# A change to a kernel

A Trainium2 kernel in raw Bass. Each change is traced through the code before it is run; then its result is given, and at the end why.

## The inputs

From the reference program:

~~~python
D_MODEL = 1024
BATCH = 1
SEQ = 1024
DEPTH = 1
CHUNK = 64
CONV_DIM = 512
CONV_WIDTH = 31
SB_HEADS = 8
SB_HEAD_DIM = 64
SB_DIM = SB_HEADS * SB_HEAD_DIM
Q_BLOCK = 128
N_BRANCH = 2
PEER_HEADS = 8
PEER_KEY_DIM = 256
PEER_HALF = PEER_KEY_DIM // 2
N_KEYS = 128
N_EXPERTS = N_KEYS * N_KEYS
PEER_TOPK = 16
TOKEN_BLOCK = 128
LN_EPS = 1e-5
DEEPNORM_ALPHA = (2.0 * DEPTH) ** 0.25
DEEPNORM_BETA = (8.0 * DEPTH) ** -0.25
COL_CONV = 0
COL_Q = COL_CONV + 2 * CONV_DIM
COL_K = COL_Q + SB_DIM
COL_V = COL_K + SB_DIM
COL_GATE = COL_V + SB_DIM
IN_COLS = COL_GATE + N_BRANCH * D_MODEL
kernel_name = "hybrid_conv_stickbreak_peer_deepnorm"
_drawn_inputs = setup_inputs
def setup_inputs(seed: int = 0) -> dict:
    key = jax.random.key(seed)
    ks = jax.random.split(key, 24)
    L, D = DEPTH, D_MODEL
    f32 = jnp.float32
    nrm = lambda k, shape, s: jax.random.normal(k, shape, f32) * s
    x = jax.random.normal(ks[0], (BATCH, SEQ, D), f32)
    w_in = nrm(ks[1], (L, D, IN_COLS), D ** -0.5)
    col_scale = jnp.ones((IN_COLS,), f32).at[COL_V:COL_GATE].set(DEEPNORM_BETA)
    w_in = w_in * col_scale
    b_in = nrm(ks[2], (L, IN_COLS), 0.02)
    conv_w_dw = nrm(ks[3], (L, CONV_WIDTH, CONV_DIM), CONV_WIDTH ** -0.5)
    conv_b_dw = nrm(ks[4], (L, CONV_DIM), 0.02)
    conv_ln_g = 1.0 + nrm(ks[5], (L, CONV_DIM), 0.02)
    conv_ln_b = nrm(ks[6], (L, CONV_DIM), 0.02)
    conv_w_pw2 = nrm(ks[7], (L, CONV_DIM, D), DEEPNORM_BETA * CONV_DIM ** -0.5)
    conv_b_pw2 = nrm(ks[8], (L, D), 0.02)
    sb_w_o = nrm(ks[9], (L, SB_DIM, D), DEEPNORM_BETA * SB_DIM ** -0.5)
    w_out = nrm(ks[10], (L, D, D), DEEPNORM_BETA * D ** -0.5)
    b_out = nrm(ks[11], (L, D), 0.02)
    ln1_g = 1.0 + nrm(ks[12], (L, D), 0.02)
    ln1_b = nrm(ks[13], (L, D), 0.02)
    peer_w_q = nrm(ks[14], (L, D, PEER_HEADS * PEER_KEY_DIM), D ** -0.5)
    peer_keys_1 = nrm(ks[15], (L, PEER_HEADS, N_KEYS, PEER_HALF), PEER_HALF ** -0.5)
    peer_keys_2 = nrm(ks[16], (L, PEER_HEADS, N_KEYS, PEER_HALF), PEER_HALF ** -0.5)
    peer_u = nrm(ks[17], (L, N_EXPERTS, D), D ** -0.5)
    peer_v = nrm(ks[18], (L, N_EXPERTS, D), DEEPNORM_BETA)
    ln2_g = 1.0 + nrm(ks[19], (L, D), 0.02)
    ln2_b = nrm(ks[20], (L, D), 0.02)
    return {"x": x, "w_in": w_in, "b_in": b_in,
            "conv_w_dw": conv_w_dw, "conv_b_dw": conv_b_dw,
            "conv_ln_g": conv_ln_g, "conv_ln_b": conv_ln_b,
            "conv_w_pw2": conv_w_pw2, "conv_b_pw2": conv_b_pw2,
            "sb_w_o": sb_w_o, "w_out": w_out, "b_out": b_out,
            "ln1_g": ln1_g, "ln1_b": ln1_b,
            "peer_w_q": peer_w_q, "peer_keys_1": peer_keys_1, "peer_keys_2": peer_keys_2,
            "peer_u": peer_u, "peer_v": peer_v,
            "ln2_g": ln2_g, "ln2_b": ln2_b}
def setup_inputs(seed=0):
    import zlib
    import numpy as np
    out = dict(_drawn_inputs(seed))
    spreads = {}
    factors = {'b_in': 3.204,
     'conv_b_dw': 3.484,
     'conv_ln_g': 4.199,
     'conv_ln_b': 4.323,
     'conv_b_pw2': 2.834,
     'ln2_g': 2.836,
     'ln2_b': 2.949}
    for name, (base, spread) in spreads.items():
        noise = np.random.default_rng([zlib.crc32(name.encode()), seed]).standard_normal(out[name].shape)
        drawn = base * np.exp(spread * noise) if base else spread * noise
        out[name] = __import__('jax').numpy.asarray(drawn.astype(out[name].dtype))
    for name, factor in factors.items():
        out[name] = (out[name] * factor).astype(out[name].dtype)
    return out
~~~

## The kernel

This version passes the check below. Parts that the changes do not touch are left out, as marked.

~~~python
import math
from contextlib import ExitStack
import concourse.bass as bass
from concourse import mybir
F32 = mybir.dt.float32
F32R = mybir.dt.float32r
BF16 = mybir.dt.bfloat16
U32 = mybir.dt.uint32
ALU = mybir.AluOpType
ACT = mybir.ActivationFunctionType
AX_X = mybir.AxisListType.X
P = 128
D = 1024
S = 1024
KD = D // P
NB = S // P
HALF = 512
CONV = 512
CC = CONV // P
TAPS = 31
PAD = TAPS - 1
HEADS = 8
DH = 64
PAIRS = HEADS // 2
PH = 8
NKEY = 128
TOPK = 16
# ... lines 28 to 31 left out
DIAGS = 4
START = 1
KB = 256
C_A, C_G, C_Q, C_K = 0, CC, 2 * CC, 3 * CC
C_GA, C_GB, C_PW = 4 * CC, 4 * CC + KD, 4 * CC + 2 * KD
C_CB = 4 * CC + 3 * KD
C_LG, C_LB = C_CB + CC, C_CB + 2 * CC
C_CW = C_CB + 3 * CC
N_COLS = C_CW + CC * TAPS
class Steps:
    def __init__(self, eng, sem, base=0, started=None):
        self.eng, self.sem, self.base, self.n, self.started = eng, sem, base, 0, started
    def link(self, ins):
        ins.then_inc(self.sem, 1)
        self.n += 1
        if self.started is None:
            self.eng.wait_ge(self.sem, self.base + self.n)
        else:
            wait_alone(self.eng, self.sem, self.base + self.n, self.started)
def wait_alone(eng, sem, value, started):
# ... lines 52 to 74 stand in the diff
    with ctx:
        def sem(name):
            return ctx.enter_context(nc.semaphore(name))
        LOW, HIGH = 128, 205
        def overlay(name, first, last, dt):
            with ExitStack() as below:
                if first:
                    below.enter_context(nc.sbuf_tensor(name + "_below", [P, first * KB], F32))
                return below.enter_context(nc.sbuf_tensor(name, [P, (last - first) * KB], dt))
        arena_low = overlay("arena_low", 0, LOW, F32)
        arena_high = overlay("arena_high", LOW, HIGH, F32)
# ... lines 86 to 89 left out
        ctx.enter_context(nc.sbuf_tensor("arenas", [P, HIGH * KB], F32))
        def at(kib, *shape):
            n = math.prod(shape)
            arena, first = (arena_low, 0) if kib < LOW else (arena_high, LOW)
            flat = arena[:, int((kib - first) * KB):int((kib - first) * KB) + n]
            if len(shape) == 1:
                return flat
            if len(shape) == 2:
                return flat.rearrange("p (a b) -> p a b", b=shape[1])
            return flat.rearrange("p (a b c) -> p a b c", b=shape[1], c=shape[2])
# ... lines 100 to 102 left out
        qT = at(32, PAIRS, S)
        kT = at(48, PAIRS, S)
        v_sb = at(128, NB, HALF)
        gate_tmp = at(48, 2, 2, HALF)
        w_v = at(112, KD, HALF)
        attT = qT
        conv = at(96, CC, S)
        conv_in = at(20, S + PAD)
# ... lines 111 to 116 left out
        w_lo_r = w_bytes[:, 4 * D:12 * D].rearrange("p (a b) -> p a b", b=4 * D)
        w1_hi_r = w1_hi_bytes[:, :].rearrange("p (j a b) -> p j a b", a=KD, b=P)
        w1_lo_r = w_bytes[:, 4 * D:8 * D].rearrange("p (j a b) -> p j a b", a=KD, b=P)
        wv_lo_r = w_bytes[:, 0:4 * D].rearrange("p (a b) -> p a b", b=HALF)
        wv_hi_r = w_bytes[:, 8 * D:12 * D].rearrange("p (a b) -> p a b", b=HALF)
        def split_products(out, w_pair, x_pair, first, last):
            (w_hi, w_lo), (x_hi, x_lo) = w_pair, x_pair
            nc.tensor.matmul(out, w_hi, x_hi, start=first, stop=False)
            nc.tensor.matmul(out, w_hi, x_lo, start=False, stop=False)
# ... lines 126 to 140 stand in the diff
        x_in = at(104, D)
        ln1_g_bc = at(36, D)
        ln1_b_bc = at(40, D)
        keysT = at(197, PH, 2, NKEY)
        x1T = at(32, KD, P)
        ln2_g_bc = at(36, D)
        ln2_b_bc = at(40, D)
        pre2 = at(44, D)
# ... lines 149 to 159 left out
        def small(name, shape, dt=F32):
            return ctx.enter_context(nc.sbuf_tensor(name, [P] + shape, dt))
        cols = small("cols", [N_COLS])
# ... lines 163 to 184 left out
        ps = ctx.enter_context(nc.psum_tensor("ps", [P, 8, HALF], F32))
        ps_flat = ps[:, :, :].rearrange("p a b -> p (a b)")
        xT_in = [sem(f"xT_in{k}") for k in range(KD)]
        cols_in = sem("cols_in")
        w_in = [sem(f"w_in{j}") for j in range(4)]
# ... lines 190 to 193 left out
        v_done = sem("v_done")
        qb_ready = sem("qb_ready")
        conv_step = sem("conv_step")
        conv_done = sem("conv_done")
        pad_ready = sem("pad_ready")
        consts = sem("consts")
        pool_step = sem("pool_step")
# ... lines 201 to 206 left out
        var_done = sem("var_done")
        std_done = sem("std_done")
        rstd_done = sem("rstd_done")
# ... lines 210 to 224 stand in the diff
        gates_done = sem("gates_done")
        x_rounded = sem("x_rounded")
        x_split = sem("x_split")
# ... lines 228 to 240 left out
        wout_done = sem("wout_done")
        pre_read = sem("pre_read")
# ... lines 243 to 245 left out
        x1_ready = sem("x1_ready")
# ... lines 247 to 254 left out
        q_ready = sem("q_ready")
# ... lines 256 to 280 left out
        def _(sp_eng):
# ... lines 282 to 304 left out
            sp_eng.dma_start(w_out[:, 0:CC, :], w_out_d[:, 0:CC, :]).then_inc(wout_in[0], 16)
            sp_eng.dma_start(w_out[:, CC:KD, :], w_out_d[:, CC:KD, :]).then_inc(wout_in[1], 16)
# ... lines 307 to 312 left out
            with sp_eng.Fori(0, PH - 1) as h:
                sp_eng.wait_ge(q_psum, h + 1)
                sp_eng.dma_start(w_q[:, PH - 1, :, :], w_q_d[:, h + 1, :, :]).then_inc(wq_in, 16)
                sp_eng.wait_ge(x1_ready, START + h + 1)
                sp_eng.dma_start(x_in, x_d[bass.ds((h + 1) * P, P), :]).then_inc(x_loaded, 16)
            sp_eng.wait_ge(wout_done, START + NB)
# ... lines 319 to 321 left out
            sp_eng.wait_ge(x1_ready, START + NB)
# ... lines 323 to 326 left out
            with sp_eng.Fori(0, NB) as b:
                sp_eng.wait_ge(out_ready, b + 1)
                sp_eng.dma_start(out_d[bass.ds(b * P, P), :], pre2).then_inc(stored, 16)
            sp_eng.wait_ge(stored, 16 * START + 16 * NB)
# ... lines 331 to 349 stand in the diff
                nc.gpsimd.tensor_tensor(w1_lo_r[:, j, :, :], w_ring[:, j, :, :], w1_hi_r[:, j, :, :].bitcast(F32),
                                        ALU.subtract).then_inc(w1_split, 1)
            with pool.Fori(1, CC) as it:
                for j in range(4):
                    wait_alone(pool, w1_rounded, it * 4 + j + 1, consts)
                    nc.gpsimd.tensor_tensor(w1_lo_r[:, j, :, :], w_ring[:, j, :, :], w1_hi_r[:, j, :, :].bitcast(F32),
                                            ALU.subtract).then_inc(w1_split, 1)
            for k in range(KD):
# ... lines 358 to 375 stand in the diff
                               pattern=[[-1, P]], channel_multiplier=1).then_inc(consts, 1)
            with pool.Fori(0, NB * PH) as t:
                wait_alone(pool, idx_ready, START + t + 1, consts)
                for s in range(TOPK):
                    if s % RING == 0:
                        pool.tensor_copy(idx_now[:, s:s + RING],
                                         idx_f[:, s:s + RING]).then_inc(idx_copied, 1)
                        wait_alone(pool, idx_copied, START + t * 2 + (s // RING + 1), consts)
                    wait_alone(pool, expert_used[s % RING], START + t * 2 + s // RING, consts)
                    pool.indirect_dma_start(
                        out=ring[:, s % RING, :], out_offset=None, in_=uv_d,
                        in_offset=bass.IndirectOffsetOnAxis(ap=idx_now[:, s:s + 1], axis=0),
# ... lines 388 to 394 stand in the diff
                    pe.wait_ge(psum_read[j], START + it)
                    for k in range(KD):
                        if j == 0:
                            pe.wait_ge(x_split, k + 1)
                        for h in range(2):
                            cs = slice(h * HALF, (h + 1) * HALF)
                            last = split_products(ps[:, 2 * j + h, :], (w1_hi_r[:, j, k, :], w1_lo_r[:, j, k, :]),
                                                  (x_hi_r[:, k, cs], x_lo_r[:, k, cs]), k == 0, k == KD - 1)
                    last.then_inc(proj_done, 1)
            pe.wait_ge(wv_in, 16)
            pe.wait_ge(bv_in, 16)
            def value_block(b):
# ... lines 407 to 410 left out
                for k in range(KD):
# ... lines 412 to 414 left out
                    last = split_products(ps[:, j, :], (x_hi_r[:, k, ts], x_lo_r[:, k, ts]),
                                          (wv_hi_r[:, k, :], wv_lo_r[:, k, :]), False, k == KD - 1)
                last.then_inc(v_done, 1)
            for j in range(4):
                pe.wait_ge(psum_read[j], START + CC)
            for b in range(6):
                value_block(b)
            pe.wait_ge(conv_done, START + CC)
            for h in range(2):
                for c in range(CC):
                    last = nc.tensor.matmul(ps[:, 4 + h, :], mean_w, conv[:, c, h * HALF:(h + 1) * HALF],
                                            start=(c == 0), stop=(c == CC - 1))
            last.then_inc(mean_done, 1)
            value_block(6)
            for c in range(CC):
                pe.wait_ge(squared, c + 1)
                for h in range(2):
                    last = nc.tensor.matmul(ps[:, 6 + h, :], mean_w, conv_sq[:, c, h * HALF:(h + 1) * HALF],
                                            start=(c == 0), stop=(c == CC - 1))
            last.then_inc(var_done, 1)
            value_block(7)
            pe.wait_ge(centred, CC)
# ... lines 437 to 496 stand in the diff
                for j in range(2):
                    pe.wait_ge(wmix_in[j], (i + 1) * 16)
                    for h in range(2):
                        cs = slice(h * HALF, (h + 1) * HALF)
                        pe.wait_ge(mixed[h], START + i * 2 + j)
                        for g in range(2):
                            if h == 0:
                                pe.wait_ge(w_split, i * 4 + (j * 2 + g + 1))
                            for k in range(KD):
                                ws = slice(g * D + k * P, g * D + (k + 1) * P)
                                last = split_products(ps[:, 4 * h + g, :], (w_hi_r[:, j, ws], w_lo_r[:, 1 - j, ws]),
                                                      (x_hi_r[:, k, cs], x_lo_r[:, k, cs]), k == 0, k == KD - 1)
                        last.then_inc(gates_done, 1)
                        for y, src in ((0, conv), (1, attT)):
                            for k in range(CC):
                                o = 2 * D + y * HALF + k * P
                                last = nc.tensor.matmul(ps[:, 4 * h + 2 + y, :], w_mix[:, 1 - j, o:o + P],
                                                        src[:, k, cs], start=(k == 0), stop=(k == CC - 1))
                        last.then_inc(branch_done, 1)
            def wout_mm(b, k0, k1):
                if k0 == 0:
                    wait_alone(pe, blk_staged, b + 1, consts)
                    pe.wait_ge(pre_read, START + b)
                for k in range(k0, k1):
                    for h in range(2):
                        last = nc.tensor.matmul(ps[:, 6 + h, :], mix_blk[:, k, :],
                                                w_out[:, k, h * HALF:(h + 1) * HALF],
                                                start=(k == 0), stop=(k == KD - 1))
                if k1 == KD:
                    last.then_inc(wout_done, 1)
            def transposes(b):
                pe.wait_ge(x1_ready, START + b + 1)
                pe.wait_ge(x1T_ready, b)
                for k in range(KD):
                    last = nc.tensor.transpose(ps_flat[:, k * P:(k + 1) * P], x1[:, b, k * P:(k + 1) * P], ident)
                last.then_inc(x1T_psum, 1)
            def queries(r, place):
                pe.wait_ge(q_ready, START + r)
                for k in range(KD):
                    last = nc.tensor.matmul(ps[:, 2, 0:2 * P], x1T[:, k, :], w_q[:, place, k, :],
# ... lines 537 to 560 left out
            def clear_y(b):
                if b >= 2:
                    pe.wait_ge(y_read, START + b - 1)
                for h in range(2):
                    nc.tensor.matmul(ps[:, y_bank(b) + h, :], zeros[:, 0:P], zeros[:, :], start=True, stop=True,
                                     skip_group_check=True)
# ... lines 567 to 599 left out
                pe.wait_ge(mixed[h], START + KD)
            pe.wait_ge(wout_in[0], 16)
# ... lines 602 to 608 stand in the diff
            pe.wait_ge(x1T_ready, 1)
            queries(0, PH - 1)
# ... lines 611 to 613 left out
            with pe.Fori(0, PH - 1) as h:
                wait_alone(pe, wq_in, 16 * h + 32, consts)
# ... lines 616 to 620 left out
            pe.wait_ge(x1_ready, START + NB)
# ... lines 622 to 633 left out
        def _(act):
            def round_w1(j):
                nc.scalar.activation(w1_hi_r[:, j, :, :], w_ring[:, j, :, :], ACT.Copy).then_inc(w1_rounded, 1)
            act.wait_ge(w_in[0], 16)
# ... lines 638 to 651 left out
            def projected(c, next_weights):
# ... lines 653 to 658 left out
                nc.scalar.activation(glu_gate, ps_flat[:, 2 * HALF:4 * HALF], ACT.Sigmoid,
                                     bias=cols[:, bass.ds(c + C_G, 1)]).then_inc(psum_read[1], 1)
                next_w1(0)
                wait_alone(act, proj_done, c * 4 + 3, cols_in)
                nc.scalar.activation(qT[:, c, :], ps_flat[:, 4 * HALF:6 * HALF], ACT.Identity,
                                     bias=q_bias8[:, bass.ds(c, 1)], scale=DH ** -0.5).then_inc(psum_read[2], 1)
                next_w1(1)
                wait_alone(act, proj_done, c * 4 + 4, cols_in)
                nc.scalar.activation(kT[:, c, :], ps_flat[:, 6 * HALF:8 * HALF], ACT.Identity,
                                     bias=cols[:, bass.ds(c + C_K, 1)]).then_inc(psum_read[3], 1)
# ... lines 669 to 673 left out
            def value_out(b):
                act.wait_ge(v_done, b + 1)
                nc.scalar.activation(v_sb[:, b, :], ps[:, b % 4, :], ACT.Copy).then_inc(psum_read[b % 4], 1)
            for b in range(4):
                value_out(b)
            for c in range(CC):
                act.wait_ge(centred, c + 1)
                nc.scalar.activation(conv_sq[:, c, :], conv[:, c, :], ACT.Square).then_inc(squared, 1)
            act.wait_ge(var_done, 1)
            nc.scalar.activation(rstd_row, ps_flat[:, 6 * HALF:8 * HALF], ACT.Sqrt,
                                 bias=eps_col[:, :]).then_inc(std_done, 1)
            for c in range(CC):
                act.wait_ge(normed, c + 1)
                nc.scalar.activation(conv[:, c, :], conv[:, c, :], ACT.Silu, bias=cols[:, C_LB + c:C_LB + c + 1],
# ... lines 688 to 724 stand in the diff
            def sigmoids(m):
                for h in range(2):
                    act.wait_ge(mixed[h], START + m)
                    wait_alone(act, gates_done, m * 2 + h + 1, cols_in)
                    for g in range(2):
                        nc.scalar.activation(gate_tmp[:, h, g, :], ps[:, 4 * h + g, :], ACT.Sigmoid,
                                             bias=cols[:, bass.ds(m + (C_GA + g * KD), 1)]).then_inc(sigs_ready, 1)
# ... lines 732 to 745 left out
            def stage_mix(b):
                wait_alone(act, wout_done, START + b, cols_in)
                nc.scalar.activation(mix_blk.rearrange("p a b -> p (a b)"), x1[:, b, :],
                                     ACT.Copy).then_inc(blk_staged, 1)
            def std1(b):
                act.wait_ge(var1_ready, b + 1)
                nc.scalar.activation(std[:, :], mv[:, 1:2], ACT.Sqrt, bias=eps_col[:, :]).then_inc(std1_ready, 1)
# ... lines 753 to 769 left out
            def expert_weights(t, g, steps):
# ... lines 771 to 777 left out
                for s in (s0, s0 + 1):
                    f = s - DIAGS
                    act.wait_ge(expert_used[f % RING], START + t * 2 + (f // RING + 1 if f >= 0 else 0))
                    nc.scalar.activation(diag[:, s % DIAGS, :], ident, ACT.Copy,
                                         scale=wcol[:, s:s + 1]).then_inc(diag_ready, 1)
# ... lines 783 to 807 left out
            def turn(t, soft, r, next_block=None, finished=None):
                steps = Steps(act, gelu_step, t * TOPK)
                for g in range(TOPK // 2):
# ... lines 811 to 819 left out
                    if r is not None and g == 5:
                        qT_out(r)
# ... lines 822 to 828 stand in the diff
            std1(0)
            x1T_out(0)
# ... lines 831 to 854 left out
        def _(dve):
# ... lines 856 to 861 left out
            dve.wait_ge(pad_ready, 1)
            with dve.Fori(0, CC) as c:
                dve.wait_ge(proj_done, c * 4 + 1)
# ... lines 865 to 880 stand in the diff
                ins.then_inc(conv_done, 1)
                assert steps.n == PAD
            dve.wait_ge(conv_done, START + CC)
            dve.wait_ge(mean_done, 1)
            for c in range(CC):
                nc.vector.tensor_tensor(conv[:, c, :], conv[:, c, :], ps_flat[:, 4 * HALF:6 * HALF],
# ... lines 887 to 889 left out
            dve.wait_ge(rstd_done, 1)
            dve.wait_ge(centred, CC)
# ... lines 892 to 928 stand in the diff
                nc.vector.tensor_tensor(w_lo_r[:, 1 - j, gs], w_mix[:, 1 - j, gs], w_hi_r[:, j, gs].bitcast(F32),
                                        ALU.subtract).then_inc(w_split, 1)
            def mix(m):
                for h in range(2):
                    dve.wait_ge(sigs_ready, m * 4 + 2 * h + 2)
                    dve.wait_ge(branch_done, m * 2 + h + 1)
                    nc.vector.scalar_tensor_tensor(out=gate_tmp[:, h, 0, :], in0=ps[:, 4 * h + 2, :],
                                                   scalar=cols[:, bass.ds(m + C_PW, 1)], in1=gate_tmp[:, h, 0, :],
                                                   op0=ALU.add, op1=ALU.mult)
                    nc.vector.tensor_tensor(gate_tmp[:, h, 1, :], ps[:, 4 * h + 3, :], gate_tmp[:, h, 1, :],
                                            ALU.mult).then_inc(mix_step, 1)
                    dve.wait_ge(mix_step, m * 2 + h + 1)
                    nc.vector.tensor_tensor(mixT[:, h * CC:(h + 1) * CC, m, :],
                                            gate_tmp[:, h, 0, :].rearrange("p (b t) -> p b t", t=P),
                                            gate_tmp[:, h, 1, :].rearrange("p (b t) -> p b t", t=P),
                                            ALU.add).then_inc(mixed[h], 1)
# ... lines 945 to 955 left out
            def layer_norm(tile, steps, var_ready, std_ready, turn, g_bc, b_bc, out):
                for h in range(2):
                    last = nc.vector.bn_stats(stats[:, h, :], tile[:, h * HALF:(h + 1) * HALF])
# ... lines 959 to 964 left out
                return nc.vector.tensor_tensor(out, tile, b_bc, ALU.add)
            def x1_block(b):
                steps = Steps(dve, ln1_step, b * 5, consts)
                dve.wait_ge(wout_done, START + b + 1)
                dve.wait_ge(x_loaded, (b + 1) * 16)
                nc.vector.scalar_tensor_tensor(out=x_in, in0=x_in, scalar=ALPHA, in1=ps_flat[:, 6 * HALF:8 * HALF],
                                               op0=ALU.mult, op1=ALU.add).then_inc(pre_read, 1)
                dve.wait_ge(pre_read, START + b + 1)
                steps.link(nc.vector.tensor_tensor(x_in, x_in, b_out_bc, ALU.add))
# ... lines 974 to 980 stand in the diff
                s_half = score[:, half, :]
                steps.link(nc.vector.max(top_v[:, half, 0:8], s_half))
                steps.link(nc.vector.max_index(top_i[:, half, 0:8], top_v[:, half, 0:8], s_half))
                steps.link(nc.vector.match_replace(s_half, top_v[:, half, 0:8], s_half, NEG))
                steps.link(nc.vector.max(top_v[:, half, 8:16], s_half))
                steps.link(nc.vector.max_index(top_i[:, half, 8:16], top_v[:, half, 8:16], s_half))
            def topk_pairs(steps, r):
                steps.link(nc.vector.tensor_tensor(cand, top_v[:, 0, :].unsqueeze(2).to_broadcast([P, TOPK, TOPK]),
                                                   top_v[:, 1, :].unsqueeze(1).to_broadcast([P, TOPK, TOPK]), ALU.add))
# ... lines 990 to 997 left out
            def expert_index(steps, r):
# ... lines 999 to 1007 left out
                wait_alone(dve, idx_copied, START + r * 2, consts)
                nc.vector.tensor_reduce(idx_f, onehot, AX_X, ALU.add).then_inc(idx_ready, 1)
# ... lines 1010 to 1015 left out
            def dots(b, t, g):
                for s in range(2 * g, 2 * g + 2):
                    dve.wait_ge(gathered[s % RING], (t * 2 + (s // RING + 1)) * 16)
                    last = nc.vector.scalar_tensor_tensor(
# ... lines 1020 to 1071 left out
            dve.wait_ge(x1_ready, START + 1)
# ... lines 1073 to 1082 left out
            dve.wait_ge(x1_ready, START + NB)
            first_block_turn(0, PH - 1, PH)
            dve.wait_ge(rows2_in, 32)
            for b in range(1, NB):
# ... lines 1087 to 1090 left out
                turn(b, t0 + PH - 1, t0 + PH if b < NB - 1 else None)
            finish(NB - 1)
def kernel(x, w_in, b_in, conv_w_dw, conv_b_dw, conv_ln_g, conv_ln_b, conv_w_pw2, conv_b_pw2, sb_w_o,
           w_out, b_out, ln1_g, ln1_b, peer_w_q, peer_keys_1, peer_keys_2, peer_u, peer_v, ln2_g, ln2_b):
    import numpy as np
    import concourse.bacc as bacc
# ... lines 1097 to 1103 stand in the diff
    def slab(w, c):
        return ktile(w[:, c:c + P]).reshape(P, w.shape[0])
    def col(v):
        return v.reshape(-1, P).T
    order = []
    for c in range(CC):
        order += [c * P, CONV + c * P, col_q + c * P, col_k + c * P]
    taps = arr(conv_w_dw).T.reshape(CC, P, TAPS).transpose(1, 0, 2).reshape(P, CC * TAPS)
    data = {
# ... lines 1113 to 1126 left out
        "b_out": arr(b_out), "ln1_g": arr(ln1_g), "ln1_b": arr(ln1_b), "ln2_g": arr(ln2_g), "ln2_b": arr(ln2_b),
# ... lines 1128 to 1131 left out
        a = np.ascontiguousarray(a)
        arrays[f"{name}_dram"] = a
        aps.append(nc.dram_tensor(f"{name}_dram", a.shape, mybir.dt.from_np(a.dtype), kind="ExternalInput").ap())
# ... lines 1135 to 1138 stand in the diff
~~~

## The check

Each version is built for the chip and then run in the instruction-level simulator with its race detector on. The run must end, and the outputs must be finite and agree with the reference within bounds. A version can fail by a data race, a semaphore race, a deadlock, NaN or inf, wrong values, a read of memory that it has not written, or a refusal by the build. The simulator fills memory that was never written with NaN and refuses most reads of bytes that still belong to an earlier tile. The race detector takes semaphore waits and drains, with what follows from them, as order. Queue order serves between TensorE's matmuls and transposes, except in the row-tile case below; on another engine it does not order a compute instruction's write after an earlier compute instruction's read, whatever the distance. It also counts as data races, when nothing orders them, two engines on one PSUM bank and 32-partition quadrant, reads included; two matmuls from different row tiles of one tiling mode into one bank and quadrant; and two Pool instructions in which different Q7 cores both read or both write the same 16 partitions, the cores being counted from each operand's start partition. A wait on an engine's compute instruction covers its earlier compute instructions. Most reads of SBUF or PSUM bytes last written under another tensor's name are refused, padding included.

## Change 1, to the kernel above

~~~diff
--- before.py
+++ after.py
@@ -52,23 +52,17 @@
     value = eng.to_reg(value)
     eng.wait_ge(started, 1)
     eng.wait_ge(sem, value)
-def attention_units():
-    return [(p, Q, kb, hd) for p in range(PAIRS) for Q in range(S // HALF) for kb in range(4 * Q + 3, -1, -1)
-            for hd in range(2)]
-UNITS = attention_units()
+UNITS = [(p, b) for p in range(PAIRS) for b in range(NB)]
 NU = len(UNITS)
-NP = NU // 2
-DIAG_NO = {u: n for n, u in enumerate(u for u, (_, Q, kb, _) in enumerate(UNITS) if kb >= 4 * Q)}
-ACC_NO = {u: n for n, u in enumerate(u for u, (_, _, kb, _) in enumerate(UNITS) if kb > 0)}
-Z_BANKS = 6
-PAIRS_AHEAD = 2
-def first_col(u):
-    _, Q, kb, _ = UNITS[u]
-    return max(0, kb * P - Q * HALF)
+GROUP = 4
+def width(n):
+    return (NB - UNITS[n][1]) * P
+def groups(n):
+    return -(-(NB - UNITS[n][1]) // GROUP)
+GROUPS = [(n, g) for n in range(NU) for g in range(groups(n))]
+GROUP_NO = {ng: i for i, ng in enumerate(GROUPS)}
 def y_bank(b):
     return 4 if b % 2 == 0 else 6
-def z_bank(u):
-    return (0, 1, 2, 3, 6, 7)[u % Z_BANKS]
 def build(nc, xT_d, x_d, w_proj_d, w_v_d, w_mix_d, w_out_d, w_q_d, keys_d, uv_d, cols_d, bv_d,
           b_out_d, ln1_g_d, ln1_b_d, ln2_g_d, ln2_b_d, out_d):
     ctx = ExitStack()
@@ -126,15 +120,15 @@
             return nc.tensor.matmul(out, w_lo, x_hi, start=False, stop=last)
         glu_gate = at(0, S)
         rstd_row = at(192, S)
-        el = at(0, 4, HALF)
-        sp = at(8, 3, HALF)
-        att = at(112, 4, HALF)
-        acc = at(20, 2, 2, HALF)
-        mean_w = at(28, P)
-        bv_row = at(28.5, HALF)
-        one_row = at(30.5, P)
-        tri = at(31, P)
-        neg_ones = at(31.5, P)
+        rest = at(0, 2, S)
+        att = at(8, 2, 2, S)
+        mean_w = at(24.5, P)
+        bv_row = at(25, HALF)
+        one_row = at(27, P)
+        starts = at(28, S)
+        eye = starts[:, 0:P]
+        stick = at(112, 2, S)
+        att_kq = at(120, 4, HALF)
         w_out = at(64, KD, D)
         b_out_bc = at(96, D)
         mix_blk = at(100, KD, P)
@@ -210,15 +204,13 @@
         normed = sem("normed")
         swish_done = sem("swish_done")
         z_done = sem("z_done")
-        abs_done = sem("abs_done")
-        e_done = sem("e_done")
-        l_done = sem("l_done")
-        sp_done = sem("sp_done")
-        sp_masked = sem("sp_masked")
-        acc_done = sem("acc_done")
-        suffix_done = sem("suffix_done")
+        rest_done = sem("rest_done")
+        beta_done = sem("beta_done")
+        stick_zero = sem("stick_zero")
+        stick_done = sem("stick_done")
         att_done = sem("att_done")
-        att_masked = sem("att_masked")
+        turned = sem("turned")
+        att_kq_done = sem("att_kq_done")
         av_done = sem("av_done")
         out_read = sem("out_read")
         wmix_in = [sem(f"wmix_in{j}") for j in range(2)]
@@ -331,19 +323,18 @@
         @block.gpsimd
         def _(pool):
             for s in (psum_read + expert_used + mixed +
-                      [pre_read, wout_done, conv_done, att_done, sp_done, suffix_done, av_done, acc_done, out_read, z_done, x1_ready, q_ready,
+                      [pre_read, wout_done, conv_done, out_read, x1_ready, q_ready,
                        qT_ready, score_ready, y_read, idx_ready, idx_copied, x1T_psum]):
                 pool.sem_inc(s, START)
             pool.sem_inc(stored, 16 * START)
-            pool.memset(conv_in[:, 0:PAD], 0.0).then_inc(pad_ready, 1)
+            pool.memset(conv_in[:, S:S + PAD], 0.0).then_inc(pad_ready, 1)
             pool.memset(mean_w, 1.0 / CONV).then_inc(consts, 1)
             pool.memset(one_row[0:1, :], 1.0).then_inc(consts, 1)
-            pool.memset(neg_ones, -1.0).then_inc(consts, 1)
             pool.memset(zeros[:, :], 0.0).then_inc(consts, 1)
-            pool.memset(tri, -1.0).then_inc(pool_step, 1)
+            pool.memset(starts, 0.0).then_inc(pool_step, 1)
             pool.iota(iota_i[:, :], pattern=[[1, TOPK]], base=0, channel_multiplier=0).then_inc(consts, 1)
             pool.wait_ge(pool_step, 1)
-            pool.affine_select(out=tri, in_=tri, compare_op=ALU.is_ge, fill=0.0, base=0,
+            pool.affine_select(out=eye, in_=eye, compare_op=ALU.not_equal, fill=1.0, base=0,
                                pattern=[[-1, P]], channel_multiplier=1).then_inc(consts, 1)
             for j in range(4):
                 pool.wait_ge(w1_rounded, j + 1)
@@ -358,18 +349,10 @@
                 pool.wait_ge(wv_rounded, k + 1)
                 nc.gpsimd.tensor_tensor(wv_lo_r[:, k, :], w_v[:, k, :], wv_hi_r[:, k, :].bitcast(F32),
                                         ALU.subtract).then_inc(wv_split, 1)
-            pool.wait_ge(var_done, 1)
-            for key, what in sorted([(u, 0) for u in DIAG_NO] + [(u + 1.5, 1) for u in DIAG_NO]):
-                u = int(key) if what == 0 else int(key - 1.5)
-                c0 = first_col(u)
-                if what == 0:
-                    pool.wait_ge(sp_done, START + u + 1)
-                    tile, signal = sp[:, u % 3, c0:c0 + P], sp_masked
-                else:
-                    pool.wait_ge(att_done, START + u + 1)
-                    tile, signal = att[:, u % 4, c0:c0 + P], att_masked
-                pool.affine_select(out=tile, in_=tile, compare_op=ALU.is_gt, fill=0.0, base=0,
-                                   pattern=[[1, P]], channel_multiplier=-1).then_inc(signal, 1)
+            for k in range(2):
+                pool.wait_ge(v_done, NB)
+                pool.memset(stick[:, k, 0:1], 0.0).then_inc(stick_zero, 1)
+            pool.wait_ge(normed, CC)
             pool.memset(ident, 0.0).then_inc(pool_step, 1)
             pool.wait_ge(pool_step, 2)
             pool.affine_select(out=ident, in_=ident, compare_op=ALU.not_equal, fill=1.0, base=0,
@@ -388,7 +371,7 @@
                     ).then_inc(gathered[s % RING], 16)
         @block.tensor
         def _(pe):
-            pe.wait_ge(consts, 6)
+            pe.wait_ge(consts, 5)
             with pe.Fori(0, 4) as it:
                 for j in range(4):
                     pe.wait_ge(w1_split, it * 4 + j + 1)
@@ -437,60 +420,55 @@
             pe.wait_ge(std_done, 1)
             for j in range(4):
                 pe.wait_ge(psum_read[j], START + 6)
-            def score_pair(n):
-                u = 2 * n
-                p, Q, kb, _ = UNITS[u]
-                c0 = first_col(u)
-                if u >= Z_BANKS:
-                    pe.wait_ge(att_done, START + u + 2 - Z_BANKS)
+            def scores_of(n):
+                p, b = UNITS[n]
+                w = width(n)
+                if n >= 1:
+                    pe.wait_ge(beta_done, 2 * n)
+                for c0 in range(0, w, HALF):
+                    c1 = min(c0 + HALF, w)
+                    for hd in range(2):
+                        r = slice(hd * DH, (hd + 1) * DH)
+                        last = nc.tensor.matmul(ps[:, 2 * hd + c0 // HALF, 0:c1 - c0], qT[r, p, b * P:(b + 1) * P],
+                                                kT[r, p, b * P + c0:b * P + c1],
+                                                start=True, stop=True, skip_group_check=True)
+                        if c1 == w:
+                            last.then_inc(z_done, 1)
+            def turn_weights(n, g):
+                i = GROUP_NO[n, g]
+                _, b = UNITS[n]
+                blocks = range(g * GROUP, min(g * GROUP + GROUP, NB - b))
                 for hd in range(2):
-                    r = slice(hd * DH, (hd + 1) * DH)
-                    nc.tensor.matmul(ps[:, z_bank(u + hd), c0:HALF], kT[r, p, kb * P:(kb + 1) * P],
-                                     qT[r, p, Q * HALF + c0:(Q + 1) * HALF],
-                                     start=True, stop=True, skip_group_check=True).then_inc(z_done, 1)
-            def suffix_mm(u):
-                p, Q, kb, hd = UNITS[u]
-                c0 = first_col(u)
-                diagonal = kb >= 4 * Q
-                old = c0 + P if diagonal else 0
-                if diagonal:
-                    pe.wait_ge(sp_masked, DIAG_NO[u] + 1)
-                else:
-                    pe.wait_ge(sp_done, START + u + 1)
-                first = kb == 4 * Q + 3
-                last = nc.tensor.matmul(ps[:, z_bank(u), c0:HALF], tri, sp[:, u % 3, c0:HALF],
-                                        start=False, stop=True, skip_group_check=True)
-                if not first:
-                    pe.wait_ge(acc_done, START + ACC_NO[u - 2] + 1)
-                    last = nc.tensor.matmul(ps[:, z_bank(u), old:HALF], neg_ones, acc[:, hd, (kb + 1) % 2, old:HALF],
-                                            start=False, stop=True, skip_group_check=True)
-                last.then_inc(suffix_done, 1)
-            def value_pair(n):
-                u = 2 * n
-                p, Q, kb, _ = UNITS[u]
-                c0 = first_col(u)
-                first = kb == 4 * Q + 3
-                if kb >= 4 * Q:
-                    pe.wait_ge(att_masked, DIAG_NO[u + 1] + 1)
-                else:
-                    pe.wait_ge(att_done, START + u + 2)
-                if first and p > 0:
-                    pe.wait_ge(out_read, START + 2 * p - 1 + Q)
-                for hd in range(2):
-                    r = slice(hd * DH, (hd + 1) * DH)
-                    nc.tensor.matmul(ps[r, 4 + Q, c0:HALF], v_sb[:, kb, p * P + hd * DH:p * P + (hd + 1) * DH],
-                                     att[:, (u + hd) % 4, c0:HALF],
-                                     start=first, stop=(kb == 0), skip_group_check=True).then_inc(av_done, 1)
-            for n in range(PAIRS_AHEAD):
-                score_pair(n)
-            for n in range(NP + 1):
-                if n < NP:
-                    suffix_mm(2 * n)
-                    suffix_mm(2 * n + 1)
-                if n + PAIRS_AHEAD < NP:
-                    score_pair(n + PAIRS_AHEAD)
-                if n >= 1:
-                    value_pair(n - 1)
+                    pe.wait_ge(att_done, 2 * n + hd + 1)
+                    if i >= 1:
+                        pe.wait_ge(att_kq_done, 2 * i - 1 + hd)
+                    for m, kb in enumerate(blocks):
+                        last = nc.tensor.transpose(ps[:, 4 + hd, m * P:(m + 1) * P],
+                                                   att[:, n % 2, hd, kb * P:(kb + 1) * P], eye)
+                    last.then_inc(turned, 1)
+            def values_of(n, g):
+                i = GROUP_NO[n, g]
+                p, b = UNITS[n]
+                blocks = range(g * GROUP, min(g * GROUP + GROUP, NB - b))
+                pe.wait_ge(att_kq_done, 2 * i + 2)
+                if b % 4 == 0 and g == 0 and n >= 8:
+                    pe.wait_ge(out_read, START + n // 4 - 1)
+                for m, kb in enumerate(blocks):
+                    for hd in range(2):
+                        r = slice(hd * DH, (hd + 1) * DH)
+                        last = nc.tensor.matmul(ps[r, 6 + b // 4, (b % 4) * P:(b % 4 + 1) * P],
+                                                v_sb[:, b + kb, p * P + hd * DH:p * P + (hd + 1) * DH],
+                                                att_kq[:, 2 * (i % 2) + hd, m * P:(m + 1) * P],
+                                                start=(kb == 0), stop=(b + kb == NB - 1), skip_group_check=True)
+                last.then_inc(av_done, 1)
+            scores_of(0)
+            for i, (n, g) in enumerate(GROUPS):
+                if g == 0 and n + 1 < NU:
+                    scores_of(n + 1)
+                turn_weights(n, g)
+                if i >= 1:
+                    values_of(*GROUPS[i - 1])
+            values_of(*GROUPS[-1])
             pe.wait_ge(swish_done, CC)
             pe.wait_ge(out_read, START + PAIRS * 2)
             with pe.Fori(0, KD // 2) as i:
@@ -602,7 +580,7 @@
             wout_mm(0, 0, CC)
             pe.wait_ge(wout_in[1], 16)
             wout_mm(0, CC, KD)
-            pe.wait_ge(consts, 7)
+            pe.wait_ge(consts, 6)
             pe.wait_ge(keys_in, 16)
             pe.wait_ge(wq_in, 16)
             transposes(0)
@@ -688,37 +666,41 @@
                                      scale=cols[:, C_LG + c:C_LG + c + 1]).then_inc(swish_done, 1)
             for b in range(4, NB):
                 value_out(b)
-            def soft_log(u):
-                c0 = first_col(u)
-                act.wait_ge(z_done, START + u + 1)
-                if u >= 4:
-                    act.wait_ge(sp_done, START + u - 3)
-                nc.scalar.activation(el[:, u % 4, c0:HALF], ps[:, z_bank(u), c0:HALF], ACT.Abs).then_inc(abs_done, 1)
-                act.wait_ge(abs_done, u + 1)
-                nc.scalar.activation(el[:, u % 4, c0:HALF], el[:, u % 4, c0:HALF], ACT.Exp, scale=-1.0).then_inc(e_done, 1)
-                act.wait_ge(e_done, u + 1)
-                nc.scalar.activation(el[:, u % 4, c0:HALF], el[:, u % 4, c0:HALF], ACT.Ln, bias=1.0).then_inc(l_done, 1)
-            def weights(u):
-                c0 = first_col(u)
-                act.wait_ge(suffix_done, START + u + 1)
-                if u >= 4:
-                    act.wait_ge(av_done, START + u - 3)
-                nc.scalar.activation(att[:, u % 4, c0:HALF], ps[:, z_bank(u), c0:HALF], ACT.Exp).then_inc(att_done, 1)
-            def evacuate(p, Q, last_unit):
-                act.wait_ge(av_done, START + last_unit + 1)
-                nc.scalar.activation(attT[:, p, Q * HALF:(Q + 1) * HALF], ps[:, 4 + Q, :], ACT.Copy).then_inc(out_read, 1)
-            act.preload_act_table_set("natural_log_exp_and_others")
-            ends = {u: UNITS[u][:2] for u in range(NU) if UNITS[u][2] == 0 and UNITS[u][3] == 1}
-            for u in range(3):
-                soft_log(u)
-            for u in range(NU):
-                if u + 3 < NU:
-                    soft_log(u + 3)
-                weights(u)
-                if u - 3 in ends:
-                    p, Q = ends[u - 3]
-                    evacuate(p, Q, u - 3)
-            evacuate(PAIRS - 1, 1, NU - 1)
+            def stick_sigmoids(n, hd):
+                w = width(n)
+                z = ps_flat[:, 2 * hd * HALF:2 * hd * HALF + w]
+                act.wait_ge(z_done, 2 * n + hd + 1)
+                if n >= 1:
+                    act.wait_ge(stick_done, 2 * n - 1 + hd)
+                nc.scalar.activation(rest[:, hd, 0:w], z, ACT.Sigmoid, scale=-1.0).then_inc(rest_done, 1)
+                if n >= 2:
+                    act.wait_ge(turned, 2 * GROUP_NO[n - 2, groups(n - 2) - 1] + hd + 1)
+                nc.scalar.activation(att[:, n % 2, hd, 0:w], z, ACT.Sigmoid).then_inc(beta_done, 1)
+            def weights_out(n, g, hd):
+                i = GROUP_NO[n, g]
+                _, b = UNITS[n]
+                w = min(GROUP, NB - b - g * GROUP) * P
+                act.wait_ge(turned, 2 * i + hd + 1)
+                if i >= 2:
+                    act.wait_ge(av_done, i - 1)
+                nc.scalar.activation(att_kq[:, 2 * (i % 2) + hd, 0:w], ps[:, 4 + hd, 0:w],
+                                     ACT.Copy).then_inc(att_kq_done, 1)
+            def evacuate(p, Q):
+                act.wait_ge(av_done, GROUP_NO[p * NB + 4 * Q + 3, groups(p * NB + 4 * Q + 3) - 1] + 1)
+                nc.scalar.activation(attT[:, p, Q * HALF:(Q + 1) * HALF], ps[:, 6 + Q, :], ACT.Copy).then_inc(out_read, 1)
+            for hd in range(2):
+                stick_sigmoids(0, hd)
+            for n in range(NU):
+                for hd in range(2):
+                    if n + 1 < NU:
+                        stick_sigmoids(n + 1, hd)
+                    weights_out(n, 0, hd)
+                for hd in range(2):
+                    if groups(n) == 2:
+                        weights_out(n, 1, hd)
+                if n % 4 == 0 and n >= 4:
+                    evacuate((n - 4) // NB, (n - 4) % NB // 4)
+            evacuate(PAIRS - 1, 1)
             def round_w(j, g):
                 nc.scalar.activation(w_hi_r[:, j, g * D:(g + 1) * D], w_mix[:, 1 - j, g * D:(g + 1) * D],
                                      ACT.Copy).then_inc(w_rounded, 1)
@@ -822,7 +804,7 @@
                     if r is not None and g == 6:
                         score_out(r)
                 assert steps.n == TOPK
-            act.wait_ge(consts, 7)
+            act.wait_ge(consts, 6)
             for h in range(2):
                 act.wait_ge(mixed[h], START + KD)
             stage_mix(0)
@@ -865,16 +847,16 @@
                 dve.wait_ge(psum_read[1], START + c + 1)
                 dve.wait_ge(conv_done, START + c)
                 nc.vector.scalar_tensor_tensor(
-                    out=conv_in[:, PAD:PAD + S], in0=ps_flat[:, 0:2 * HALF], scalar=cols[:, bass.ds(c + C_A, 1)],
+                    out=conv_in[:, 0:S], in0=ps_flat[:, 0:2 * HALF], scalar=cols[:, bass.ds(c + C_A, 1)],
                     in1=glu_gate, op0=ALU.add, op1=ALU.mult).then_inc(psum_read[0], 1)
                 dve.wait_ge(psum_read[0], START + c + 1)
                 steps = Steps(dve, conv_step, c * PAD)
-                steps.link(nc.vector.tensor_scalar(conv[:, c, :], conv_in[:, 0:S],
+                steps.link(nc.vector.tensor_scalar(conv[:, c, :], conv_in[:, PAD:PAD + S],
                                                    cols[:, bass.ds(c * TAPS + C_CW, 1)],
                                                    cols[:, bass.ds(c + C_CB, 1)], ALU.mult, ALU.add))
                 for k in range(1, TAPS):
                     ins = nc.vector.scalar_tensor_tensor(
-                        out=conv[:, c, :], in0=conv_in[:, k:k + S], scalar=cols[:, bass.ds(c * TAPS + (C_CW + k), 1)],
+                        out=conv[:, c, :], in0=conv_in[:, PAD - k:PAD - k + S], scalar=cols[:, bass.ds(c * TAPS + (C_CW + k), 1)],
                         in1=conv[:, c, :], op0=ALU.mult, op1=ALU.add)
                     if k < TAPS - 1:
                         steps.link(ins)
@@ -892,37 +874,19 @@
             for c in range(CC):
                 nc.vector.tensor_tensor(conv[:, c, :], conv[:, c, :], rstd_row, ALU.mult).then_inc(normed, 1)
             dve.wait_ge(normed, CC)
-            def softplus(u):
-                c0 = first_col(u)
-                dve.wait_ge(l_done, u + 1)
-                if u >= 3:
-                    dve.wait_ge(suffix_done, START + u - 2)
-                    dve.wait_ge(acc_done, START + sum(v <= u - 3 for v in ACC_NO))
-                nc.vector.scalar_tensor_tensor(out=sp[:, u % 3, c0:HALF], in0=ps[:, z_bank(u), c0:HALF], scalar=0.0,
-                                               in1=el[:, u % 4, c0:HALF], op0=ALU.max, op1=ALU.add).then_inc(sp_done, 1)
-            def accumulate(u):
-                _, Q, kb, hd = UNITS[u]
-                if kb == 0:
-                    return
-                c0 = first_col(u)
-                diagonal = kb >= 4 * Q
-                old = c0 + P if diagonal else 0
-                first = kb == 4 * Q + 3
-                if diagonal:
-                    dve.wait_ge(sp_masked, DIAG_NO[u] + 1)
-                    ins = nc.vector.tensor_copy(acc[:, hd, kb % 2, c0:old], sp[:, u % 3, c0:old])
-                else:
-                    dve.wait_ge(sp_done, START + u + 1)
-                if not first:
-                    dve.wait_ge(acc_done, START + ACC_NO[u - 2] + 1)
-                    ins = nc.vector.tensor_tensor(acc[:, hd, kb % 2, old:HALF], acc[:, hd, (kb + 1) % 2, old:HALF],
-                                                  sp[:, u % 3, old:HALF], ALU.add)
-                ins.then_inc(acc_done, 1)
-            softplus(0)
-            for u in range(NU):
-                if u + 1 < NU:
-                    softplus(u + 1)
-                accumulate(u)
+            def break_stick(n, hd):
+                w = width(n)
+                dve.wait_ge(rest_done, 2 * n + hd + 1)
+                nc.vector.tensor_tensor_scan(stick[:, hd, 1:w], rest[:, hd, 0:w - 1], starts[:, 0:w - 1], 0.0,
+                                             ALU.mult, ALU.add).then_inc(stick_done, 1)
+                dve.wait_ge(stick_done, 2 * n + hd + 1)
+                dve.wait_ge(beta_done, 2 * n + hd + 1)
+                nc.vector.tensor_tensor(att[:, n % 2, hd, 0:w], att[:, n % 2, hd, 0:w], stick[:, hd, 0:w],
+                                        ALU.mult).then_inc(att_done, 1)
+            dve.wait_ge(stick_zero, 2)
+            for n in range(NU):
+                for hd in range(2):
+                    break_stick(n, hd)
             def split_w(j, g, turn):
                 gs = slice(g * D, (g + 1) * D)
                 dve.wait_ge(w_rounded, turn * 2 + g + 1)
@@ -974,7 +938,7 @@
                 layer_norm(x_in, steps, var1_ready, std1_ready, b, ln1_g_bc, ln1_b_bc,
                            x1[:, b, :]).then_inc(x1_ready, 1)
                 assert steps.n == 5
-            dve.wait_ge(consts, 6)
+            dve.wait_ge(consts, 5)
             nc.vector.tensor_copy(iota16[:, :], iota_i[:, :]).then_inc(iota_ready, 1)
             dve.wait_ge(iota_ready, 1)
             def topk_half(steps, half):
@@ -1097,7 +1061,7 @@
     from concourse.bass_utils import run_bass_kernel_spmd
     def arr(a):
         return np.asarray(a)[0]
-    x2, wi, bi = arr(x), arr(w_in), arr(b_in)
+    x2, wi, bi = arr(x)[::-1], arr(w_in), arr(b_in)
     col_q, col_k, col_v, col_g = 1024, 1536, 2048, 2560
     def ktile(w):
         return w.reshape(w.shape[0] // P, P, w.shape[1]).transpose(1, 0, 2)
@@ -1135,4 +1099,4 @@
     out = nc.dram_tensor("out_dram", (S, D), F32, kind="ExternalOutput").ap()
     build(nc, *aps, out)
     r = run_bass_kernel_spmd(nc, [arrays], core_ids=[0])
-    return r.results[0]["out_dram"].reshape(1, S, D)
+    return r.results[0]["out_dram"][::-1].reshape(1, S, D)
~~~

### Trace

1. Hunks, in order.
- Units: `UNITS` becomes 32 (pair p, query block b); `width(n) = (8-b)*128`, groups of up to 4 key blocks. `GROUPS` has 12 entries per pair (b=0..3 two groups, b=4..7 one), 48 in all.
- Buffers: `rest` 0–8 KiB, `att` 8–24, `mean_w` 24.5–25, `bv_row` 25–27, `one_row` 27–27.5, `starts` 28–32 with `eye` its first 128 columns, `stick` 112–120, `att_kq` 120–128.
- Semaphores: the softplus set is replaced by `rest_done`, `beta_done`, `stick_zero`, `stick_done`, `turned`, `att_kq_done`; `z_done`, `att_done`, `av_done` lose their START.
- Pool: padding moves to `conv_in[:, S:S+PAD]`, `neg_ones` goes, `starts`/`eye` replace `tri`, masks are replaced by two memsets of `stick[:, k, 0:1]`.
- PE: scores in banks 0–3, transposes in 4–5, values in 6–7.
- ACT: two sigmoids, weight copies, evacuation. DVE: scan and multiply.
- Convolution taps reversed; the host reverses x and the output.

2. Semantics. With reversed rows, query r at original time S-1-r sees keys at reversed index above r. Stick-breaking takes keys nearest first, so reversed order scans forward. `scores_of` computes z[query, key] for keys b*P..S. The weight for key j is sigmoid(z_j) times the product of (1-sigmoid) over keys strictly between query and j. Is the diagonal block masked? `rest` and `att` hold all columns from b*P, including key columns c <= row. The old code had `affine_select` with `is_gt` on sp and att for every diagonal block; change 1 deletes it. The new code has `rest` written by `ACT.Sigmoid, scale=-1.0` over `0:w`, `stick` scanned from column 0 with `starts`, and `att` multiplied with no affine_select.

3. Does `starts` do the masking? The scan is `state = rest[c]*state + starts[c]`, initial 0.0, writing `stick[:, hd, 1:w]` from `rest[0:w-1]`, `starts[0:w-1]`. `starts` is zero except in the identity at column = row (`affine_select ... not_equal, fill=1.0`, `channel_multiplier=1`, pattern -1). For row r the state stays 0 through columns c<r; at c=r it becomes 0*rest+1=1, stored at stick column r+1. At c=r+1 it becomes rest[r+1], stored at r+2. Thus stick[c]=0 for c<=r, 1 at r+1, and the product of rest over r+1..c-1 after. Column 0 is 0 by memset. Weights at the diagonal and earlier become att*0=0, strictly masked, as `is_gt` gave. The scan replaces the masks exactly. Row 127: c=127 gives stick[128]=1, in the next block; for b=7, w=128, row 127 has all zeros, matching the first original token with no keys.

4. Convolution. Original out[t]=sum_k w_k in[t-PAD+k]. Reversed r=S-1-t needs in at r+PAD-k. `conv_in[:, PAD-k:PAD-k+S]` gives this, with k=0 at PAD..PAD+S, and trailing zeros at S..S+PAD. Both x forms must be reversed: `x2 = arr(x)[::-1]` serves both if the arrays use x2; the construction is left out, but contiguity is forced by `np.ascontiguousarray(a)`. The output is reversed back. PEER and gates are per token.

5. Memory below 32 KiB. `conv_in` at 20 has 1054 floats, 4216 bytes, ending at 24.117 KiB; `mean_w` at 24.5 is clear. `bv_row` ends at 27, `one_row` 27.5, `starts` 28–32, `qT` 32. `glu_gate` 0–4 overlaps `rest`; `conv_in` overlaps `att[:,1,1]` (20–24) and 116 bytes past 24, unused by att. Reads of the left-out `conv_sq`, x_hi, w buffers matter below. `keysT` and other places are not changed.

6. Are `stick` (112–120) and `att_kq` (120–128) free? `w_v` is 112–128, consumed by `wv_rounded` (ACT) and the Pool split; the old `att` already used 112–120. `att_kq` extends to 120–128. `conv` is 96–112. Readers of `w_v`: ACT rounding and Pool subtract `wv_lo_r`. Pool memset waits `v_done >= NB`, reached after PE used every `wv_lo_r`, hence after all Pool splits finished; the ACT rounding preceded the splits. If `conv_sq` lies at 112–128, its readers matter too: PE's variance matmuls precede `value_block(7)`, whose `v_done` is the eighth increment. PE instructions complete in order, so v_done=8 also covers `var_done`. The DVE scan waits `stick_zero` 2, so follows. ACT writes `att_kq` after `turned`, which follows `att_done`. Those bytes are thus covered wherever `conv_sq` lies.

7. `rest`/`att` first writes: ACT `stick_sigmoids(0,0)` waits `z_done >= 1`. PE scores come after `std_done` and `psum_read[j] >= START+6` for all j. Count psum_read: 4 from projection, plus value_out b%4 twice each gives 6 on top of START. `psum_read[0]` includes DVE's increments. Old readers of 0–4: DVE reads of `glu_gate`, followed by conv_done and mean_done before PE's value_block; PE waited `conv_done`. `conv_in` 20–24: last read precedes `conv_done` START+CC, on which PE waits; covered. Old bv/one_row reads are PE's, before v_done. If `bv_row` is DMA'd, nothing here shares 25–27.5. `mean_w` at 24.5 is untouched by att (ends 24).

8. `starts` at 28–32 overlaps what before? Formerly mean_w, bv_row, one_row, tri, neg_ones occupied 28–32, all startup values, so nothing else used 28–32 then. 24.117–28 previously held `acc` 20–28, only written in attention. Was something at 24.5–28 early? `conv_in` alone at 20 is printed. Lines 111–116 are left out. Later overlays of 28–32: `x1T` starts at 32; `w_lo_r`, `w_hi` names are in unseen tensors. `ident` is moved to wait `normed >= CC` where it formerly followed `var_done` and all masks; its memory sits in the left-out smalls or `ident` overlay. If it shares the `rstd_row` region at 192, `normed` 4 covers the DVE reads of `rstd_row`, which explains that wait.

9. Consts count. Pool increments: mean_w, one_row, zeros, iota, eye =5; ident =6. Waits changed 6→5 and 7→6; the eye select is the last of the five. `pool_step` 1 from starts, 2 from ident's memset; unchanged. `affine_select` in place on `eye` waits `pool_step`. DVE reads all of `starts`: `consts >= 5`? Attention follows PE work gated by consts 5, so z_done→ACT→rest_done chains to it. Are other `consts` users semaphore-race safe? `wait_alone` uses >=1.

10. PE/ACT scores handoff. `scores_of(n+1)` waits `beta_done >= 2(n+1)`: both sigmoids of unit n finished; rest read precedes on the same ACT queue, and a wait covers earlier instructions. z_done per head: w=1024 loops c0=0,512; increment at c1==w for each head, so heads 0 then 1; values 2n+1, 2n+2. Head 0 waited at 2n+1: when head 1's second matmul still runs it uses banks 2,3; ACT reads banks 0,1. In the c0=0 pass, hd 1 writes bank 2. No bank clash. Row tiles: hd 0 uses K rows 0–63, hd 1 rows 64–127, in different banks. Do head-0 and head-1 row tiles hit one bank? Banks 0,1 against 2,3: no. Next, bank 2 last written by rows 64 again in the next unit. From value matmuls (full rows, full tile mode) banks 0–3 were read since.

11. ACT order against deadlock. ACT: sig(0,0), sig(0,1); n=0: sig(1,0), weights(0,0,0), sig(1,1), weights(0,0,1), then group 1. PE: scores(0), scores(1) (wait beta_done 2), turn(0,0) waits att_done 1,2. sig(1,0) needs z_done 3 and stick_done 1. DVE: scan(0,0) needs rest_done 1; multiply needs beta_done 1. weights(0,0,0) needs turned 1. Fine. turn(0,1), i=1: hd 0 waits att_kq_done 1, hd 1 waits 2. Then values(0,0) waits att_kq_done 2. At i=2: scores(2) waits beta_done 4: sig(1,1) sits before weights(0,0,1), available. weights(0,1,hd): turned 3,4; available. turn(1,0) i=2 waits att_kq_done 3, 4: given by weights(0,1,*). But at n=1 ACT first does sig(2,0): z_done 5, from scores(2), earlier than turn(1,0); att reuse waits turned for unit 0's last group: GROUP_NO=1, 2+hd+1=3. Good. weights(1,0,0) i=2 waits av_done 1: values(0,0), issued after turn(0,1). Good. weights(1,1): i=3 av_done 2: values(0,1) issued after turn(1,0). Good. Evacuation at n=4: evacuates unit 3's half, awaiting av_done GROUP_NO(3,1)+1=8: values(3,1), i=7, issued after turn(4,0) at i=8; turn(4,0) needs att_kq_done 15,16, given before. ACT at n=4 has done weights(4,0), so turned is met. At n=8, evacuate(0,1): GROUP_NO(7,0)=11, av_done 12, issued after turn(8,0). Fine. The last: evacuate(3,1) av_done 48.

12. `values_of` out_read: b=0, n=8: wait START+1 (evacuation of p=0,Q=0, at n=4). b=4, n=12: START+2 (after n=8). n=16: START+3, done at n=12. Right. values(12,0) is issued after turn(13,0); out_read 2 came at n=8. Final `START+8` matches eight evacuations.

13. attT aliases qT. Evacuate(p,Q) writes qT[:, p, Q*512..]; readers are scores of units p*8+4Q..+3. Evacuate Q=0 after av_done 8, which PE issued after those scores. kT is not overwritten.

14. PSUM first use. Bank 4–5 before: mean (ps 4,5) read by DVE before `centred`, awaited. Bank 6–7 var read by ACT, `std_done` awaited. Transposes write up to 512 columns, one bank per head. `turn` hd 0 at i waits att_kq_done 2i-1, which is weights head 0 of i-1: the sequence is 2(i-1)+1=2i-1. Right. Within a weights group order is hd 0, hd 1, preserved for both groups. ACT reads bank 4 while PE writes bank 5. Values accumulate in banks 6+Q: heads go to partitions 0–63 and 64–127, contraction 128 rows, so column tiles. Start flags: `start=(kb == 0)` clears bits over the whole bank × two quadrants. Block b's later accumulations would break if another b's start intervened in that bank: unit n's groups (n,0),(n,1) are finished before (n+1,0), since values follow GROUPS order. Finished columns retain data. `stop` at b+kb==7. Transposes with identity `eye` fp32 into fp32 PSUM; the first transpose with start semantics only clears bits, and nothing accumulates.

15. dtypes and operands. `att` is F32 via `at`; matmul v_sb F32 with att_kq F32. The scan's four operands are all SBUF, full partitions. Scan hd slices: `rest[:, hd, 0:127]` width 127 for b=7. Data1 add with multiply order: op0 mult with data0, op1 add with data1. Overlap: `stick` output separate.

16. DVE hazards. Scan(n+1,hd) writes stick[hd] after multiply(n,hd) read it: a DVE write after an earlier DVE read. Is it ordered? scan(n+1,hd) waits rest_done 2n+3+hd. The chain: the first activation of sig(n+1,hd), which raises rest_done, waits z_done and stick_done only; scores(n+1) waits beta_done. None of these awaits the multiply of n,hd. DVE itself: after multiply(n,0), break_stick(n,1) waits stick_done 2n+2, which is on scan(n,1), issued after multiply(n,0); a wait on an instruction covers earlier ones, so multiply(n,0) is covered before scan(n+1,0). For hd 1: multiply(n,1), then break_stick(n+1,0) scans and waits stick_done 2n+3, covering multiply(n,1), before scan(n+1,1). Closed by `dve.wait_ge(stick_done, 2 * n + hd + 1)`.

17. ACT rest overwrite: sig(n+1,hd) waits `stick_done >= 2(n+1)-1+hd` = 2n+1+hd, the scan of (n,hd). att slot overwrite waits turned of n-2, PE's reads, which follow DVE's att_done. att_kq slot i%2 waits av_done i-1, values of i-2. In ACT, rest is written by ACT again: ordered by the wait through DVE on rest_done.

18. Semaphore races: each semaphore has one incrementing engine; stick_zero is Pool only, and both memsets hit different columns with no Q7 conflict: both cover all partitions at the same start.

19. Reuse after attention. `mixT` and `gate_tmp` at 48 (kT) are written after `mixed`/gates; gate sigmoids wait gates_done, issued after all scores. Weight loads by SP into lines left out wait on something unseen; SP hunks do not change, so any SP wait on START-based av_done or att_done would now be off by one. START incs for `z_done, att_done, av_done` were dropped, and printed SP lines show none of these. `mix_blk`, `w_out` 64–104 are unchanged. Later users of 112–128 and 0–28 follow PE's end of attention or evacuation as before; `preload_act_table_set` removal leaves Sigmoid tables to be loaded by the build.

20. Numerics: sigmoids and products stay within [0,1], no logs. Q bias and 1/8 scaling are unchanged, and score orientation is swapped consistently. Weights outside the valid region are exactly 0.

21. Forecast. No fault was found in printed lines. The riskiest access is DVE's scan rewriting `stick` after its own read, closed by the other head's `stick_done` wait; the remaining risk lies in left-out placement around 24–32 and 120–128 KiB. A pass is expected.

Verdict before the run: it passes the check (chance of passing: 77 in 100).

### Result

The version passed the check. It also gave the right result on a Trainium2 chip.

## Why change 1 passed

A near version failed with a data race:

~~~text
RaceCondition: Single-core race (core 0)
WRITE(arena_high) without proper synchronization with prior op WRITE(arena_high) which is DVE instruction #142, but this WRITE is only synchronized with DVE instructions through #141.
Prior Instruction I-9995 : DVE Reciprocal wait:S[std_done]>=1 out=[dt.float32@arena_high_set+16384:[[19712, 128], [1, 1024]]] in=[dt.float32@arena_high_set+16384:[[19712, 128], [1, 1024]]]  update:S[rstd_done]++1
Current Instruction I-308 :  PL Memset out=[dt.float32@arena_high_set+16896:[[19712, 128], [1, 128]]] mode=Const constant=0  update:S[pool_step]++1
~~~

From that version to this one:

~~~diff
--- before.py
+++ after.py
@@ -353,4 +353,5 @@
                 pool.wait_ge(v_done, NB)
                 pool.memset(stick[:, k, 0:1], 0.0).then_inc(stick_zero, 1)
+            pool.wait_ge(normed, CC)
             pool.memset(ident, 0.0).then_inc(pool_step, 1)
             pool.wait_ge(pool_step, 2)
~~~

The easiest break is Pool's clearing of `ident`. `rstd_row = at(192, S)` covers 192 to 196 KiB, and the message places the cleared 128 floats at element 16896 of `arena_high`, which is 16896 / 256 = 66 KiB above LOW, so 194 to 194.5 KiB, inside `rstd_row`. The memset and the DVE Reciprocal in I-9995 write the same bytes.

Before the change, Pool reached `pool.memset(ident, 0.0)` only after the diagonal masks, each waiting `sp_done` or `att_done`; DVE produced `sp_done` after its own `dve.wait_ge(normed, CC)`. The change deletes those masks and their waits. In their place only `pool.wait_ge(v_done, NB)` stands, before the two `stick` memsets, and value matmuls do not depend on the Reciprocal. The near version stopped there: the memset I-308 was ordered with DVE through #141, the Reciprocal being #142.

The added `pool.wait_ge(normed, CC)` waits for DVE's fourth multiply by `rstd_row`. A wait on an engine's compute instruction covers its earlier compute instructions, so it covers the Reciprocal's write and the four reads. The rule comes from the check and the message. The masks' arithmetic is replaced by the scan seeded from `starts`, as the passing result confirms.

The trace in hindsight. The forecast was right. Step 8 decided it: it tied the moved wait to `rstd_row`, but only under "If it shares the rstd_row region at 192", since `ident`'s address is left out; the message settles it at 194 KiB. Step 21 ranked the `stick` rewrite riskiest and put the remaining doubt at 24–32 and 120–128 KiB; the near failure lay at 194 KiB.

Step 5, "116 bytes past 24": the 4216 bytes of `conv_in` end 120 bytes past 24 KiB. Step 7 puts `conv_done` and `mean_done` "before PE's value_block"; PE issues blocks 0 to 5 before it waits for `conv_done`, and only blocks 6 and 7 follow. The scores come after that wait, so its conclusion stands.

Step 15, "The scan's four operands are all SBUF": three are SBUF tensors, the fourth is the immediate 0.0. Step 18, "each semaphore has one incrementing engine": `out_read` has Pool's START and ACT, and `psum_read[0]` Pool, DVE and ACT.

Steps 4, 5, 6 and 19 rest partly on left-out lines; the pass settles those doubts for this version.

To carry over. When a change deletes a block from one engine's queue, list the waits that went with it. For each later write on that queue, find a remaining wait that covers the last write and read of the same bytes under any overlapping name.
